# A change to a kernel

A Trainium2 kernel in Tile. Each change is traced through the code before it is run; then its result is given, and at the end why.

## The inputs

From the reference program:

~~~python
D_MODEL = 1024
BATCH = 1
SEQ = 512
DEPTH = 1
POOL_WINDOWS = (2, 4, 8, 16)
POOL_GROUPS = 4
POOL_W = D_MODEL // 2
POOL_GC = POOL_W // POOL_GROUPS
HEAD_DIM = 64
B_HEADS = 8
B_W = B_HEADS * HEAD_DIM
IDX_HEADS = 8
IDX_DIM = 32
DSA_TOPK = 256
C_HEADS = 8
C_KV_GROUPS = 2
C_W = C_HEADS * HEAD_DIM
KVW = C_KV_GROUPS * HEAD_DIM
CMP_LEN = 32
CMP_STRIDE = 16
SLC_LEN = 64
SLC_N = 16
WIN = 512
FORCE_BONUS = 1e4
N_BRANCH = 3
QBLK = 128
LN_EPS = 1e-5
NEG = -1e30
ALPHA = (2 * DEPTH) ** 0.25
BETA = (8 * DEPTH) ** -0.25
IN_WIDTHS = (POOL_W, POOL_W,
             B_W, HEAD_DIM, HEAD_DIM, B_W,
             IDX_HEADS * IDX_DIM, IDX_DIM, IDX_HEADS,
             C_W, KVW, KVW, KVW, KVW, KVW, KVW,
             C_HEADS * 3, C_W,
             N_BRANCH * D_MODEL)
N_IN = sum(IN_WIDTHS)
kernel_name = "hybrid_pool_dsa_nsa_deepnorm"
_drawn_inputs = setup_inputs
def setup_inputs(seed: int = 0) -> dict:
    key = jax.random.key(seed)
    ks = jax.random.split(key, 19)
    nrm = lambda k, shape, s: jax.random.normal(k, shape, jnp.float32) * s
    L, D = DEPTH, D_MODEL
    return {
        "x": nrm(ks[0], (BATCH, SEQ, D), 1.0),
        "w_in": nrm(ks[1], (L, D, N_IN), D ** -0.5),
        "b_in": nrm(ks[2], (L, N_IN), 0.02),
        "pool_w": nrm(ks[3], (L, POOL_GROUPS, POOL_GC, POOL_GC), POOL_GC ** -0.5),
        "pool_b": nrm(ks[4], (L, POOL_GROUPS, POOL_GC), 0.02),
        "pool_scale": 1.0 + nrm(ks[5], (L, POOL_W), 0.02),
        "cmp_pos_k": nrm(ks[6], (L, CMP_LEN, HEAD_DIM), 0.1),
        "cmp_pos_v": nrm(ks[7], (L, CMP_LEN, HEAD_DIM), 0.1),
        "cmp_w1_k": nrm(ks[8], (L, CMP_LEN * HEAD_DIM, HEAD_DIM), (CMP_LEN * HEAD_DIM) ** -0.5),
        "cmp_w2_k": nrm(ks[9], (L, HEAD_DIM, HEAD_DIM), HEAD_DIM ** -0.5),
        "cmp_w1_v": nrm(ks[10], (L, CMP_LEN * HEAD_DIM, HEAD_DIM), (CMP_LEN * HEAD_DIM) ** -0.5),
        "cmp_w2_v": nrm(ks[11], (L, HEAD_DIM, HEAD_DIM), HEAD_DIM ** -0.5),
        "w_proj_a": nrm(ks[12], (L, POOL_W, D), POOL_W ** -0.5 * BETA),
        "w_proj_b": nrm(ks[13], (L, B_W, D), B_W ** -0.5 * BETA),
        "w_proj_c": nrm(ks[14], (L, C_W, D), C_W ** -0.5 * BETA),
        "w_o": nrm(ks[15], (L, D, D), D ** -0.5 * BETA),
        "ln_g": 1.0 + nrm(ks[16], (L, D), 0.02),
        "ln_b": nrm(ks[17], (L, D), 0.02),
    }
def setup_inputs(seed=0):
    import zlib
    import numpy as np
    out = dict(_drawn_inputs(seed))
    spreads = {}
    factors = {'b_in': 8.0,
     'pool_b': 8.0,
     'pool_scale': 8.0,
     'cmp_pos_k': 8.0,
     'cmp_pos_v': 8.0,
     'cmp_w1_k': 8.0,
     'cmp_w2_k': 8.0,
     'cmp_w1_v': 4.354,
     'cmp_w2_v': 4.023,
     'w_proj_b': 3.043,
     'w_proj_c': 2.923,
     'ln_g': 2.86,
     'ln_b': 2.874}
    for name, (base, spread) in spreads.items():
        noise = np.random.default_rng([zlib.crc32(name.encode()), seed]).standard_normal(out[name].shape)
        drawn = base * np.exp(spread * noise) if base else spread * noise
        out[name] = __import__('jax').numpy.asarray(drawn.astype(out[name].dtype))
    for name, factor in factors.items():
        out[name] = (out[name] * factor).astype(out[name].dtype)
    return out
~~~

## The kernel

This version passes the check below.

~~~python
from contextlib import ExitStack
import concourse.bass as bass
import concourse.tile as tile
from concourse import mybir
from concourse._compat import with_exitstack
F32 = mybir.dt.float32
F32R = mybir.dt.float32r
BF = mybir.dt.bfloat16
F16 = mybir.dt.float16
AF = mybir.ActivationFunctionType
OP = mybir.AluOpType
AX = mybir.AxisListType
PSUM = bass.MemoryType.PSUM
S = 512
D = 1024
NT = S // 128
KT = D // 128
NEG = -1e30
MARK = -3e38
PSC = 2.0 ** 14
ALPHA = 2.0 ** 0.25
NV = 352
I_IQ, I_KK, I_CQ, I_KC, I_VC, I_CZ, I_BQ, I_BZ, I_AX, I_AZ, I_G = (
    1, 3, 5, 9, 10, 11, 15, 19, 23, 27, 31)
NTILES = I_G + 24
EARLY = (0, I_KK)
@with_exitstack
def trunk(ctx, tc, a, out, dbg=None):
    nc = tc.nc
    dbg = dbg or (lambda *_: None)
    cp = ctx.enter_context(tc.tile_pool(name="cp", bufs=1))
    bp = ctx.enter_context(tc.tile_pool(name="bp", bufs=1))
    sp = ctx.enter_context(tc.tile_pool(name="sp", bufs=2))
    pd = ctx.enter_context(tc.tile_pool(name="pd", bufs=2, space=PSUM))
    pm = ctx.enter_context(tc.tile_pool(name="pm", bufs=1, space=PSUM))
    pq = ctx.enter_context(tc.tile_pool(name="pq", bufs=3, space=PSUM))
    pv = ctx.enter_context(tc.tile_pool(name="pv", bufs=2, space=PSUM))
    BUFS = {"x": 8, "wst": 2, "wh": 2, "wl": 2, "s": 3, "p": 2, "pt": 2, "t": 19, "b": 6}
    def big(tag, name, dt=F32, shape=(128, 2, 512)):
        return bp.tile(list(shape), dt, tag=tag, name=name, bufs=BUFS[tag])
    def sm(name, n=8, bufs=4):
        return sp.tile([128, n], F32, tag=name, name=name, bufs=bufs)
    def dps(name):
        return pd.tile([128, 512], F32, tag="pd", name=name)
    def qps(name):
        return pq.tile([128, 512], F32, tag="pq", name=name)
    def mps(name):
        return pm.tile([128, 512], F32, tag="pm", name=name)
    def f(ap):
        return ap.bitcast(F32)
    def split(h, l, src):
        nc.scalar.activation(h, src, AF.Copy)
        nc.vector.tensor_sub(l, src, f(h))
    def mm3(ps, wh, wl, rh, rl, start, stop):
        nc.tensor.matmul(ps, wh, rh, start=start, stop=False)
        nc.tensor.matmul(ps, wh, rl, start=False, stop=False)
        nc.tensor.matmul(ps, wl, rh, start=False, stop=stop)
    def const(name):
        t = cp.tile(list(a[name].shape), F32, name=name)
        nc.sync.dma_start(t, a[name])
        return t
    POOL = [False]
    def load_w(src, n, tag="w"):
        st = big("wst", f"{tag}_st", F32, (128, 1024))
        h = big("wh", f"{tag}_h", F32R, (128, 1024))
        l = big("wl", f"{tag}_l", F32R, (128, 1024))
        with tc.high_priority():
            nc.sync.dma_start(st[:, :n], src)
            nc.scalar.activation(h[:, :n], st[:, :n], AF.Copy)
            eng = nc.gpsimd if POOL[0] else nc.vector
            eng.tensor_sub(l[:, :n], st[:, :n], f(h[:, :n]))
        return h, l
    xh = [big("x", f"xh{i}", F32R) for i in range(4)]
    xl = [big("x", f"xl{i}", F32R) for i in range(4)]
    early = {}
    xst = [big("pt", f"xst{i}", F32, (128, 4, 512)) for i in range(2)]
    def load_x(k):
        st = xst[k // 4][:, k % 4]
        dma = nc.sync.dma_start(st, a["xT"][:, k, :])
        split(xh[k // 2][:, k % 2, :], xl[k // 2][:, k % 2, :], st)
        return dma
    def load_early(i, c, n):
        if i not in early:
            early[i] = [big(t, f"w{i}{c}", d, (128, 1024)) for t, c, d in (
                ("s", "s", F32), ("t", "h", F32R), ("t", "l", F32R))]
        s = slice(c * 1024 // n, (c + 1) * 1024 // n)
        st, h, l = early[i]
        nc.sync.dma_start(st[:, s], a["wt"][i][:, s])
        split(h[:, s], l[:, s], st[:, s])
    bias = const("bias")
    with tc.high_priority():
        for k in "a01b23c4d567":
            if k in "abcd":
                load_early(EARLY["abcd".index(k) % 2], "abcd".index(k) // 2, 2)
            else:
                dma = load_x(int(k))
    ctx.enter_context(tc.issue_after(dma.ins))
    def X(part, k, s0=0, s1=S):
        return (xh, xl)[part][k // 2][:, k % 2, s0:s1]
    bhalf = cp.tile([128, NTILES], F32, name="bhalf")
    nc.vector.tensor_scalar(bhalf, bias, 0.5, None, op0=OP.mult)
    def dense(i, m=128, s0=0, ps=None):
        wh, wl = early[i][1:] if i in early else load_w(a["wt"][i], 1024, f"w{i}")
        ps = (ps or dps)(f"d{i}")
        n = S - s0
        for k in range(KT):
            w = slice(k * 128, k * 128 + m)
            mm3(ps[:m, :n], wh[:, w], wl[:, w], X(0, k, s0), X(1, k, s0), k == 0, k == KT - 1)
            yield
        return ps[:, :n], bias[:, i:i + 1]
    def hi(dst, src, b):
        nc.scalar.activation(dst, src, AF.Identity, bias=b)
    def lo(dst, src, b, h):
        nc.vector.scalar_tensor_tensor(dst, src, b, f(h), op0=OP.add, op1=OP.subtract)
    LOW, UPP = slice(0, 64), slice(64, 128)
    def keystack(name, ps, b, r):
        o = LOW if r == UPP else UPP
        kk = big("t", name, F32R)
        hi(kk[r, 0], ps[r], b[r])
        lo(kk[r, 1], ps[r], b[r], kk[r, 0])
        nc.gpsimd.tensor_copy(kk[o], f(kk[r]))
        return kk
    def keypair(g):
        ps, b = yield from dense(I_KK + g, ps=dps if g else qps)
        return [keystack(f"kk{g}{i}", ps, b, (LOW, UPP)[i]) for i in range(2)]
    def queries(i, name):
        ps, b = yield from dense(i)
        q = big("t", name, F32R)
        for hh, r, o in ((0, LOW, UPP), (1, UPP, LOW)):
            hi(q[r, hh], ps[r], b[r])
            lo(q[o, hh], ps[r], b[r], q[r, hh])
        return q
    VH = cp.tile([128, NT, 320], F16, name="vh")
    VL = cp.tile([128, NT, 320], F16, name="vl")
    IW = cp.tile([128, NT, 8], F32, name="iw")
    GS = cp.tile([128, NT, 24], F32, name="gs")
    vscale = cp.tile([128, 1], F32, name="vscale")
    yscale = cp.tile([128, 1], F32, name="yscale")
    ident = cp.tile([128, 128], F32, name="ident")
    def values():
        nc.sync.dma_start(ident, a["ident"])
        bve = big("b", "bve", F32, (128, NV))
        nc.sync.dma_start(bve, bass.AP(tensor=a["bve"].tensor, offset=a["bve"].offset, ap=[[0, 128], [1, NV]]))
        wv = []
        for c in range(4):
            st = big("ppss"[c], f"wvst{c}", F32, (128, 2, NV))
            h = big("t", f"wvh{c}", F32R, (128, 2, NV))
            l = big("t", f"wvl{c}", F32R, (128, 2, NV))
            with tc.high_priority():
                nc.sync.dma_start(st, a["wve"][:, 2 * c:2 * c + 2, :])
                split(h, l, st)
            wv.append((h, l))
        vv = [big("s", f"v32{i}", F32, (128, 2, NV)) for i in range(2)]
        mx = sm("vmx", NT, 1)
        for ts in ((0, 1, 2), (3,)):
            ps = {t: qps(f"ve{t}")[:, :NV] for t in ts}
            for k in range(KT):
                for t in ts:
                    mm3(ps[t], X(0, k, t * 128, t * 128 + 128), X(1, k, t * 128, t * 128 + 128),
                        wv[k // 2][0][:, k % 2, :], wv[k // 2][1][:, k % 2, :], k == 0, k == KT - 1)
                    yield
            for t in ts:
                v = vv[t // 2][:, t % 2]
                nc.vector.tensor_add(v, ps[t], bve)
                nc.vector.tensor_reduce(mx[:, t:t + 1], v[:, :320], AX.X, OP.max, apply_absolute_value=True)
            for t in ts:
                v = vv[t // 2][:, t % 2]
                nc.vector.tensor_scalar(IW[:, t], v[:, 320:328], 8 ** -0.5 * 32 ** -0.5, None, op0=OP.mult)
                nc.scalar.activation(GS[:, t], v[:, 328:352], AF.Tanh, scale=0.5)
        nc.vector.tensor_scalar(GS, GS, 1.0, PSC * 0.5, op0=OP.add, op1=OP.mult)
        VS.extend((vv, mx))
    VS = []
    def vscales():
        vv, mx = VS
        nc.vector.tensor_reduce(mx[:, :1], mx, AX.X, OP.max)
        vm = mps("vmt")[:, :128]
        nc.tensor.transpose(vm, mx[:, :1].to_broadcast([128, 128]), ident)
        e2 = sm("ve2", 1, 1)
        nc.vector.tensor_reduce(e2, vm, AX.X, OP.max)
        nc.vector.tensor_scalar(e2, e2, 2.0 ** -100, None, op0=OP.max)
        eb = sp.tile([128, 1], mybir.dt.uint32, name="eb", bufs=1)
        nc.vector.tensor_scalar(eb, e2.bitcast(mybir.dt.uint32), 0x7F800000, None, op0=OP.bitwise_and)
        nc.vector.reciprocal(vscale, eb.bitcast(F32))
        nc.vector.tensor_scalar(vscale, vscale, 2.0 ** 13, None, op0=OP.mult)
        nc.vector.tensor_scalar(yscale, eb.bitcast(F32), 2.0 ** -14 / PSC, None, op0=OP.mult)
        for i in range(2):
            t, v = slice(2 * i, 2 * i + 2), vv[i]
            nc.scalar.activation(VH[:, t], v[:, :, :320], AF.Copy, scale=vscale)
            nc.vector.scalar_tensor_tensor(VL[:, t], v[:, :, :320], vscale, VH[:, t], op0=OP.mult, op1=OP.subtract)
        yield
    KI = cp.tile([128, 512], F32R, name="ki")
    QI, KB, negm = [], [], {}
    def dsa_keys():
        ps, b = yield from dense(0, m=96, ps=qps)
        hi(KI[64:96], ps[64:96], b[64:96])
        lo(KI[96:128], ps[64:96], b[64:96], KI[64:96])
        nc.gpsimd.tensor_copy(KI[0:64], f(KI[64:128]))
        KB.append(keystack("kb", ps, b, LOW))
    def index_queries(i):
        ps, b = yield from dense(I_IQ + i, s0=128, ps=dps if i else qps)
        for hh in range(4):
            if hh % 2 == 0:
                q2 = big("t", f"qi{i}{hh}", F32R)
            q = q2[:, hh % 2, :384]
            r = [slice(32 * (hh ^ z), 32 * (hh ^ z) + 32) for z in range(4)]
            l, o = (r[2], r[3]) if hh % 2 == 0 else (r[3], r[2])
            nc.gpsimd.memset(f(q[o]), 0.0)
            hi(q[r[0]], ps[r[0]], b[r[0]])
            lo(q[l], ps[r[0]], b[r[0]], q[r[0]])
            nc.gpsimd.tensor_copy(q[r[1]], f(q[r[0]]))
            QI.append(q)
    def index_scores(j):
        n = (j + 1) * 128
        acc = cp.tile([128, n], F32, name=f"acc{j}")
        for h in range(8):
            ps = qps(f"is{j}{h}")[:, :n]
            nc.tensor.matmul(ps, QI[h][:, (j - 1) * 128:j * 128], KI[:, :n], start=True, stop=True)
            rel = big("b", "rel", F32, (128, 512))[:, :n]
            nc.scalar.activation(rel, ps, AF.Relu)
            if h == 0:
                nc.vector.tensor_scalar(acc, rel, IW[:, j, 0:1], None, op0=OP.mult)
            else:
                nc.vector.scalar_tensor_tensor(acc, rel, IW[:, j, h:h + 1], acc, op0=OP.mult, op1=OP.add)
            yield
        dg = acc[:, j * 128:n]
        nc.vector.tensor_add(dg, dg, cmask[:, 384:512])
        dbg(f"score{j}", acc)
        negm[j] = acc
    def topk_round(j):
        m8 = sm("m8", 8, 6)
        nc.vector.max(m8, negm[j])
        nc.vector.match_replace(negm[j], m8, negm[j], MARK)
    def topk_end(j):
        nc.vector.tensor_scalar(negm[j], negm[j], MARK, NEG, op0=OP.not_equal, op1=OP.mult)
        dbg(f"negm{j}", negm[j])
    KCH = cp.tile([128, 2, 32], F32R, name="kch")
    KCL = cp.tile([128, 2, 32], F32R, name="kcl")
    VC = [cp.tile([128, 2, 4, 64], BF, name=f"vc{p}") for p in range(3)]
    CP = {}
    def compress_in(i, nm):
        pos = const("pos" + nm)
        w1s = big("s", "w1s", F32, (128, 16, 64))
        w1h = big("t", "w1h", F32R, (128, 16, 64))
        w1l = big("t", "w1l", F32R, (128, 16, 64))
        nc.sync.dma_start(w1s, a["w1" + nm])
        split(w1h, w1l, w1s)
        ps, b = yield from dense(i)
        bk = big("s", "bk", F32, (128, 2, 31, 16))
        for g in range(2):
            r = (LOW, UPP)[g]
            for hf in range(2):
                nc.vector.scalar_tensor_tensor(
                    bk[64 * hf:64 * hf + 64, g],
                    ps[r, 16 * hf:16 * hf + 496].rearrange("p (n l) -> p n l", l=16), b[r],
                    pos[r, None, 16 * hf:16 * hf + 16].to_broadcast([64, 31, 16]),
                    op0=OP.add, op1=OP.add)
        bh = big("t", "bkh", F32R, (128, 62, 16))
        bl = big("t", "bkl", F32R, (128, 62, 16))
        split(bh, bl, bk.rearrange("p g n l -> p (g n) l"))
        CP[nm] = w1h, w1l, bh, bl
    def compress_mid(nm, m):
        w2s, w2h, w2l = (big("b", n, d, (64, m)) for n, d in (("w2s", F32), ("w2h", F32R), ("w2l", F32R)))
        nc.sync.dma_start(w2s, a["w2" + nm])
        split(w2h, w2l, w2s)
        w1h, w1l, bh, bl = CP[nm]
        ps = mps("cp" + nm)[:64, :62]
        for l in range(16):
            mm3(ps, w1h[:, l, :], w1l[:, l, :], bh[:, :, l], bl[:, :, l], l == 0, l == 15)
            if l % 4 == 3:
                yield
        th = sp.tile([64, 62], F32, name="th", bufs=1)
        nc.scalar.activation(th, ps, AF.Tanh, scale=0.5)
        z = big("b", "hz", F32, (64, 2, 4, 32))
        nc.vector.memset(z, 0.0)
        for g in range(2):
            c = slice(31 * g, 31 * g + 31)
            nc.vector.scalar_tensor_tensor(z[:, g, :, :31], th[:, None, c].to_broadcast([64, 4, 31]), 1.0,
                                           ps[:, None, c].to_broadcast([64, 4, 31]), op0=OP.add, op1=OP.mult)
        zh = big("b", "hth", F32R, (64, 2, 4, 32))
        zl = big("b", "htl", F32R, (64, 2, 4, 32))
        split(zh, zl, z)
        CP[nm] = zh, zl, w2h, w2l
    def compress_k():
        HH, HL, w2h, w2l = CP["k"]
        ps = mps("kc")[:, :64].rearrange("p (g n) -> p g n", g=2)
        mm3(ps, w2h, w2l, HH[:, :, 0, :], HL[:, :, 0, :], True, True)
        nc.scalar.activation(KCH, ps, AF.Copy, scale=0.5)
        nc.vector.scalar_tensor_tensor(KCL, ps, 0.5, f(KCH), op0=OP.mult, op1=OP.subtract)
        yield
    def compress_v():
        HH, HL, w2h, w2l = CP["v"]
        bmask = const("bmask")
        v32 = sp.tile([128, 2, 64], F32, name="vc32", bufs=1)
        ps = mps("vc")[:, :128].rearrange("p (g d) -> p g d", g=2)
        for g in range(2):
            mm3(ps[:, g], HH[:, g].rearrange("p r n -> p (r n)"), HL[:, g].rearrange("p r n -> p (r n)"),
                w2h, w2l, True, True)
        nc.vector.tensor_scalar(v32, ps, vscale, 0.5, op0=OP.mult, op1=OP.mult)
        for p in range(3):
            v1 = sp.tile([128, 2, 64], BF, name="vc1", bufs=2)
            nc.vector.tensor_copy(v1, v32)
            if p < 2:
                nc.vector.tensor_sub(v32, v32, v1)
            for g in range(2):
                nc.vector.tensor_mul(VC[p][:, g], v1[:, g, None, :].to_broadcast([128, 4, 64]),
                                     bmask[:, :, None].to_broadcast([128, 4, 64]))
        yield
    def silu2(i, dst):
        ps, b = yield from dense(i)
        nc.scalar.activation(dst, ps, AF.Tanh, scale=0.5, bias=bhalf[:, i:i + 1])
        nc.gpsimd.tensor_scalar(dst, dst, 1.0, 1.0, op0=OP.add, op1=OP.mult)
        nc.vector.scalar_tensor_tensor(dst, ps, b, dst, op0=OP.add, op1=OP.mult)
    class Unit:
        def __init__(self, nm, acc, j, Q, K, mask, vcol, gate, start):
            self.nm, self.acc, self.j, self.Q, self.K = nm, acc, j, Q, K
            self.mask, self.vcol, self.gate, self.start = mask, vcol, gate, start
            self.nsub = 1 if j < 2 else 2
            self.pt = None
        def front(self, u):
            nm, j, Q, K, gate = self.nm, self.j, self.Q, self.K, self.gate
            n, nk = (j + 1) * 128, j + 1
            nsub = self.nsub
            nh = 4 // nsub
            s = big("s", "s" + nm, F32, (128, nh, n))
            mx, den = sm("mx", 4), sm("den", 4)
            for i in range(nh):
                h = u * nh + i
                ps = qps("qk" + nm)[:, :n]
                q = Q[h // 2][:, h % 2, j * 128:(j + 1) * 128]
                nc.tensor.matmul(ps, q, K[:, 0, :n], start=True, stop=False)
                nc.tensor.matmul(ps, q, K[:, 1, :n], start=False, stop=True)
                nc.vector.tensor_tensor_reduce(s[:, i], ps, self.mask, 1.0, -3e38, OP.add, OP.max, mx[:, i:i + 1])
                yield
            nb = sm("nb", 4)
            nc.vector.tensor_scalar(nb[:, :nh], mx[:, :nh], -0.125, None, op0=OP.mult)
            for i in range(nh):
                nc.scalar.activation(s[:, i], s[:, i], AF.Exp, scale=0.125, bias=nb[:, i:i + 1],
                                     accum_out=den[:, i:i + 1])
            r = sm("r", 4)
            nc.vector.reciprocal(r[:, :nh], den[:, :nh])
            if gate is None:
                nc.vector.tensor_scalar(r[:, :nh], r[:, :nh], PSC, None, op0=OP.mult)
            else:
                nc.vector.tensor_mul(r[:, :nh], r[:, :nh], gate[:, u * nh:(u + 1) * nh])
            p = big("p", "p" + nm, F16, (128, 2, nh, n))
            for i in range(nh):
                nc.scalar.activation(p[:, 0, i], s[:, i], AF.Copy, scale=r[:, i:i + 1])
                self.last = nc.vector.scalar_tensor_tensor(p[:, 1, i], s[:, i], r[:, i:i + 1], p[:, 0, i],
                                                           op0=OP.mult, op1=OP.subtract)
            m = 2 * nh * nk
            if u == 0:
                self.pt = big("pt", "pt" + nm, F16, (128, nsub * m, 128))
            nc.sync.dma_start_transpose(self.pt[:, u * m:(u + 1) * m, :], p.rearrange("p z i n -> p (z i n)"))
        def back(self):
            if self.nsub == 1:
                pw = self.pt.rearrange("p (z s i k) t -> p z i k s t", z=2, s=2, i=2)
            else:
                pw = self.pt.rearrange("p (s z i k) t -> p z i k s t", s=2, z=2, i=2)
            start = self.start
            for k in range(self.j + 1):
                for z, v in ((0, VH), (0, VL), (1, VH)):
                    for hf in range(2):
                        nc.tensor.matmul(self.acc[64 * hf:64 * hf + 64], v[:, k, self.vcol:self.vcol + 64],
                                         pw[:, z, hf, k], start=start, stop=False, skip_group_check=True)
                    start = False
                yield
    def cmp_probs(g, Q):
        ps = mps("sc").rearrange("p (j h n) -> p j h n", j=4, h=4)
        for j in range(NT):
            yield
            for h in range(4):
                q = Q[h // 2][:, h % 2, j * 128:(j + 1) * 128]
                nc.tensor.matmul(ps[:, j, h, :], q, KCH[:, g, :], start=True, stop=False)
                nc.tensor.matmul(ps[:, j, h, :], q, KCL[:, g, :], start=False, stop=True)
        s = big("b", "cs", F32, (128, 4, 4, 32))
        for j in range(NT):
            nc.vector.tensor_add(s[:, j], ps[:, j], mcmp[:, j, None, :].to_broadcast([128, 4, 32]))
        sv = s.rearrange("p j h n -> p (j h) n")
        mx, den, r = sm("cmx", 16, 1), sm("cden", 16, 1), sm("cr", 16, 1)
        nc.vector.tensor_reduce(mx, sv, AX.X, OP.max)
        nc.vector.tensor_sub(sv, sv, mx[:, :, None].to_broadcast([128, 16, 32]))
        nc.scalar.activation(sv, sv, AF.Exp, scale=0.125)
        nc.vector.tensor_reduce(den, sv, AX.X, OP.add)
        nc.vector.reciprocal(r, den)
        rv = r.rearrange("p (j h) -> p j h", h=4)
        nc.vector.tensor_mul(rv, rv, GS[:, :, 12 * g:12 * g + 12:3])
        nc.vector.tensor_scalar(rv[:, 0], rv[:, 0], rowv, None, op0=OP.mult)
        nc.vector.tensor_mul(sv, sv, r[:, :, None].to_broadcast([128, 16, 32]))
        p = big("b", "cpp", F16, (128, 2, 512))
        s2 = s.rearrange("p j h n -> p (j h n)")
        nc.scalar.activation(p[:, 0], s2, AF.Copy)
        nc.vector.tensor_sub(p[:, 1], s2, p[:, 0])
        pt = sp.tile([128, 8, 128], F16, name="cpt", bufs=1)
        nc.sync.dma_start_transpose(pt, p.rearrange("p z n -> p (z n)"))
        return pt
    def cmp_av(acc, j, g, pt):
        for e in range(2):
            for z, vp in ((0, 0), (0, 1), (0, 2), (1, 0), (1, 1)):
                nc.tensor.matmul(acc[:, e, :], VC[vp][:, g, 2 * e:2 * e + 2, :].rearrange("p a d -> p (a d)"),
                                 pt[:, 4 * z + j, :], start=False, stop=False, skip_group_check=True)
    def finish(acc, j, Z, y):
        c = slice(j * 128, j * 128 + 128)
        nc.vector.scalar_tensor_tensor(y[:, :, c], acc, yscale, Z[:, :, c], op0=OP.mult, op1=OP.mult)
    def psum_acc(name):
        return pv.tile([128, 2, 128], F32, tag="pv", name=name)
    YA = []
    PL = {}
    def pool_setup():
        plw = big("b", "plw", F32, (128, 4, 128))
        nc.sync.dma_start(plw, a["pool_w"])
        pl = big("t", "plhl", F32R, (128, 2, 4, 128))
        split(pl[:, 0], pl[:, 1], plw)
        PL["w"] = pl
        for n in ("pool_b", "pool_scale", "rcnt"):
            PL[n] = const(n)
    def pool_x(g):
        w = 2 << g
        ps, b = yield from dense(I_AX + g)
        x0 = big("b", "x0", F32, (128, 512))
        nc.scalar.activation(x0, ps, AF.Identity, bias=b)
        cur = x0
        for i in range(g + 1):
            nxt = big("b", "xs", F32, (128, 512))
            sft = 1 << i
            nc.gpsimd.tensor_add(nxt[:, sft:], cur[:, sft:], cur[:, :S - sft])
            nc.gpsimd.tensor_copy(nxt[:, :sft], cur[:, :sft])
            cur = nxt
        e = sm("pe", 16, 1)
        nc.vector.tensor_mul(e[:, :w - 1], cur[:, :w - 1], PL["rcnt"][:, :w - 1])
        nc.vector.tensor_sub(e[:, :w - 1], e[:, :w - 1], x0[:, :w - 1])
        nc.vector.scalar_tensor_tensor(x0, cur, 1.0 / w, x0, op0=OP.mult, op1=OP.subtract)
        nc.vector.tensor_copy(x0[:, :w - 1], e[:, :w - 1])
        PL["x", g] = x0
    def pool_z(g):
        z = PL["z", g] = big("b", "za", F32, (128, 512))
        yield from silu2(I_AZ + g, z)
        nc.gpsimd.tensor_scalar(z, z, PL["pool_scale"][:, g:g + 1], 0.5, op0=OP.mult, op1=OP.mult)
    def pool_y(g):
        z = PL["z", g]
        ph, pl = big("b", "ph", F32R, (128, 512)), big("b", "pl", F32R, (128, 512))
        split(ph, pl, PL["x", g])
        ps = mps("pool")
        mm3(ps, PL["w"][:, 0, g], PL["w"][:, 1, g], ph, pl, True, True)
        yield
        nc.vector.scalar_tensor_tensor(z, ps, PL["pool_b"][:, g:g + 1], z, op0=OP.add, op1=OP.mult)
        if g % 2 == 0:
            YA.append((big("t", f"yah{g}", F32R), big("t", f"yal{g}", F32R)))
        split(YA[g // 2][0][:, g % 2], YA[g // 2][1][:, g % 2], z)
        dbg(f"ya{g}", z)
    M32 = []
    def gate_d(d, br):
        i = I_G + 3 * d + br
        ps, b = yield from dense(i)
        t = big("b", "tg", F32, (128, 512))
        nc.scalar.activation(t, ps, AF.Tanh, scale=0.5, bias=bhalf[:, i:i + 1])
        return t
    def branch_d(d, br, Y, t, dst):
        wh, wl = load_w(a["wp"][br, d], 512, f"wp{br}")
        ps = dps("pp")
        for e in range(4):
            w = slice(e * 128, e * 128 + 128)
            yh, yl = Y[e // 2]
            mm3(ps, wh[:, w], wl[:, w], yh[:, e % 2], yl[:, e % 2], e == 0, e == 3)
            yield
        nc.vector.scalar_tensor_tensor(dst, t, 1.0, ps, op0=OP.add, op1=OP.mult)
    tg, YS, MH, ML = {}, {}, [], []
    def merge_g(br, d):
        tg[br, d] = yield from gate_d(d, br)
    def merge(br, d):
        if d + 1 < KT:
            yield from merge_g(br, d + 1)
        t = tg[br, d]
        if br == 0:
            if d % 2 == 0:
                M32.append(big("t", f"m{d}"))
            yield from branch_d(d, 0, YA, t, M32[d // 2][:, d % 2])
        else:
            yield from branch_d(d, br, YS[br], t, t)
            m = M32[d // 2][:, d % 2]
            nc.gpsimd.tensor_add(m, m, t)
            if br == 1:
                if d == 0:
                    MH.extend(big("pt", f"mh{i}", F32R, (128, 4, 512)) for i in range(2))
                    ML.extend(big(t, f"ml{i}", F32R) for i, t in enumerate("sspp"))
                split(MH[d // 4][:, d % 4], ML[d // 2][:, d % 2], m)
                dbg(f"m{d}", m)
    def split_y(br, src):
        YS[br] = []
        for g in range(2):
            h, l = big("t", f"yh{br}{g}", F32R), big("t", f"yl{br}{g}", F32R)
            split(h, l, src[g])
            YS[br].append((h, l))
    kk, qc, qb, zc, zb, cpt = {}, {}, {}, {}, {}, {}
    YC, YB = [], []
    def gate(d, g, i, e, name):
        if e == 0:
            d[g] = big("t", name)
        yield from silu2(i, d[g][:, e])
    def f_kk(g):
        kk[g] = yield from keypair(g)
    def f_qc(g, e):
        q = yield from queries(I_CQ + 2 * g + e, f"cq{g}{e}")
        qc.setdefault(g, []).append(q)
    def f_qb(g, e):
        q = yield from queries(I_BQ + 2 * g + e, f"bq{g}{e}")
        qb.setdefault(g, []).append(q)
    def f_zc(g, e):
        yield from gate(zc, g, I_CZ + 2 * g + e, e, f"zc{g}")
    def f_zb(g, e):
        yield from gate(zb, g, I_BZ + 2 * g + e, e, f"zb{g}")
    def f_cp(g):
        cpt[g] = yield from cmp_probs(g, qc[g])
    def f_pool():
        pool_setup()
        return
        yield
    flags = set()
    class Stream:
        def __init__(self, items):
            self.items, self.cur, self.credit, self.done = list(items), None, 0.0, set()
        def step(self, n=1.0):
            self.credit += n
            while self.credit >= 1:
                if self.cur is None:
                    while self.items and isinstance(self.items[0], str) and self.items[0] in flags:
                        self.items.pop(0)
                    if not self.items or isinstance(self.items[0], str):
                        self.credit = 0
                        return False
                    self.key = self.items.pop(0)
                    self.cur = self.key[0](*self.key[1:])
                try:
                    next(self.cur)
                    self.credit -= 1
                except StopIteration:
                    self.cur = None
                    self.done.add((self.key[0].__name__, *(z for z in self.key[1:] if isinstance(z, int))))
            return True
        def until(self, *keys):
            while any(k not in self.done for k in keys):
                assert self.step(1.0), keys
        def rest(self):
            while self.step(1.0):
                pass
    cmask = const("cmask")
    ctx.enter_context(tc.manual_schedule(engines={mybir.EngineType.PE}))
    st = Stream([(dsa_keys,)])
    st2 = Stream([(f_kk, 0)])
    for n in (2, 1, 1, 1, 1, 1, 2):
        for _ in range(n):
            st.step()
        for _ in range(n):
            st2.step()
    Stream([(index_queries, 0), (f_qc, 0, 0), (index_queries, 1), (f_qc, 0, 1), (values,)]).rest()
    mcmp, rowv = const("mcmp"), const("rowv")
    POOL[0] = True
    F = Stream([(compress_in, I_KC, "k"), (vscales,), (compress_in, I_VC, "v"), (f_zc, 0, 0), (compress_mid, "k", 128),
                (f_zc, 0, 1), (compress_k,), (compress_mid, "v", 64), (f_qc, 1, 0), (compress_v,), (f_cp, 0),
                (f_qc, 1, 1), (f_kk, 1), (f_pool,), (pool_x, 0), (pool_z, 0), (pool_x, 1), (pool_z, 1), (pool_y, 0),
                (pool_x, 2), (pool_y, 1), (pool_z, 2), (pool_x, 3), (pool_y, 2), (pool_z, 3), (merge_g, 0, 0),
                (pool_y, 3), (f_zc, 1, 0), (f_zc, 1, 1), (f_cp, 1), "c0"] +
               [(merge, 0, d) for d in range(4)] +
               [(f_qb, 0, 0), (f_qb, 0, 1), (f_zb, 0, 0), (f_zb, 0, 1)] +
               [(merge, 0, d) for d in range(4, KT)] +
               [(merge_g, 2, 0), "c1", (f_qb, 1, 0), (f_qb, 1, 1), (f_zb, 1, 0), (f_zb, 1, 1)] +
               [(merge, 2, d) for d in range(KT)])
    ix = Stream([(index_scores, j) for j in (1, 2, 3)])
    while ix.step():
        F.step(1.5)
    rounds = [(topk_round, j) for _ in range(16) for j in (1, 2, 3)] + [(topk_end, j) for j in (1, 2, 3)]
    tkn = [0.0]
    def tk(n):
        tkn[0] += n
        while rounds and tkn[0] >= 1:
            tkn[0] -= 1
            fn, j = rounds.pop(0)
            fn(j)
    work = []
    for g in range(2):
        for j in (3, 2, 1, 0):
            for br in range(2):
                work.append(("c", g, j, br))
    for g in range(2):
        for j in range(NT):
            work.append(("b", g, j, 0))
    LAG = 2
    backs = []
    accs = {}
    nsub = 0
    def tick(n):
        F.step(n)
    def flush(limit):
        while backs and backs[0][0] <= limit:
            _, un, w = backs.pop(0)
            kind, g, j, br = w
            for _ in un.back():
                tick(RATE[kind] * 0.1)
            if kind == "b":
                F.until(("f_zb", g, 0), ("f_zb", g, 1))
                finish(un.acc, j, zb[g], YB[g])
            elif br == 1:
                F.until(("f_cp", g), ("compress_v",), ("f_zc", g, 0), ("f_zc", g, 1))
                cmp_av(un.acc, j, g, cpt[g])
                finish(un.acc, j, zc[g], YC[g])
                if j == 0:
                    flags.add(f"c{g}")
                    if g == 1:
                        split_y(2, YC)
    RATE = {"c": 11.0, "b": 10.0}
    for w in work:
        kind, g, j, br = w
        if kind == "c":
            if br == 0:
                accs[w[:3]] = psum_acc(f"yc{g}{j}")
            F.until(*([("f_kk", g)] if g else []), *([("f_qc", g, e) for e in range(2)] if g else []))
            if j == 3 and br == 0:
                YC.append(big("t", f"yc{g}"))
            gv = GS[:, j, :].rearrange("p (h b) -> p h b", b=3)
            un = Unit(f"c{g}{j}{br}", accs[w[:3]], j, qc[g], kk[g][br], cmask[:, (3 - j) * 128:],
                      64 + 128 * br + 64 * g, gv[:, 4 * g:4 * g + 4, 1 + br], br == 0)
        else:
            F.until(("f_qb", g, 0), ("f_qb", g, 1))
            if j == 0:
                YB.append(big("t", f"yb{g}"))
            if j:
                tk(100)
            un = Unit(f"b{g}{j}", psum_acc(f"yb{g}{j}"), j, qb[g], KB[0], cmask[:, 384:] if j == 0 else negm[j],
                      0, None, True)
        for u in range(un.nsub):
            for _ in un.front(u):
                tick(RATE[kind] * 0.6 / (4 // un.nsub))
            with tc.issue_after(un.last.ins):
                tk(2.3)
            nsub += 1
            tick(RATE[kind] * 0.15)
            flush(nsub - LAG)
        backs.append((nsub, un, w))
    flush(1000)
    F.rest()
    POOL[0] = False
    split_y(1, YB)
    R = Stream([(merge_g, 1, 0)] + [(merge, 1, d) for d in range(KT)])
    R.rest()
    lng, lnb = big("t", "lng", F32, (128, 1024)), big("t", "lnb", F32, (128, 1024))
    for t_, nme in ((lng, "ln_g"), (lnb, "ln_b")):
        nc.sync.dma_start(t_, bass.AP(tensor=a[nme].tensor, offset=a[nme].offset, ap=[[0, 128], [1, D]]))
    Zt = [big(t, f"z{i}", F32, (128, 1024)) for i, t in enumerate("tttt")]
    for t in range(NT):
        nc.sync.dma_start(Zt[t], a["x"][t * 128:(t + 1) * 128, :])
        nc.gpsimd.tensor_scalar(Zt[t], Zt[t], ALPHA, 1.0, op0=OP.mult, op1=OP.mult)
    for hf in range(2):
        WO = []
        for c in range(4):
            h, l = big("x", f"woh{hf}{c}", F32R), big("x", f"wol{hf}{c}", F32R)
            st = big("wst", "wo_st", F32)
            nc.sync.dma_start(st, a["wo"][hf, c])
            split(h, l, st)
            WO.append((h, l))
        for t in range(NT):
            ps = dps("wo")
            c = slice(t * 128, (t + 1) * 128)
            for k in range(KT):
                wh, wl = WO[k // 2]
                mm3(ps, MH[k // 4][:, k % 4, c], ML[k // 2][:, k % 2, c], wh[:, k % 2], wl[:, k % 2],
                    k == 0, k == KT - 1)
            z = Zt[t][:, hf * 512:(hf + 1) * 512]
            nc.vector.scalar_tensor_tensor(z, ps, 0.5, z, op0=OP.mult, op1=OP.add)
            if hf == 0:
                continue
            z = Zt[t]
            st = sm("bst", 12)
            for q in range(2):
                nc.vector.bn_stats(st[:, 6 * q:6 * q + 6], z[:, 512 * q:512 * q + 512])
            mv, ve, y, e = sm("mv", 2), sm("ve", 1), sm("rs", 1), sm("nw", 1)
            nc.vector.bn_aggr(mv, st)
            nc.vector.tensor_scalar(ve, mv[:, 1:2], 1e-5, None, op0=OP.add)
            nc.scalar.activation(y, ve, AF.Sqrt)
            nc.vector.reciprocal(y, y)
            nc.vector.tensor_mul(e, y, y)
            nc.vector.tensor_mul(e, e, ve)
            nc.vector.tensor_scalar(e, e, -0.5, 1.5, op0=OP.mult, op1=OP.add)
            nc.vector.tensor_mul(y, y, e)
            for q in range(2):
                c = slice(512 * q, 512 * q + 512)
                nc.vector.scalar_tensor_tensor(z[:, c], z[:, c], mv[:, 0:1], lng[:, c], op0=OP.subtract, op1=OP.mult)
            for q in range(2):
                c = slice(512 * q, 512 * q + 512)
                nc.vector.scalar_tensor_tensor(z[:, c], z[:, c], y, lnb[:, c], op0=OP.mult, op1=OP.add)
                nc.sync.dma_start(out[t * 128:(t + 1) * 128, c], z[:, c])
def layout(v):
    import numpy as np
    v = {k: np.asarray(x) for k, x in v.items()}
    x, w, b = v["x"][0], v["w_in"][0], v["b_in"][0]
    names = ["a_x", "a_z", "b_q", "b_k", "b_v", "b_z", "i_q", "i_k", "i_w", "c_q", "c_kc", "c_vc", "c_ks",
             "c_vs", "c_kw", "c_vw", "c_g", "c_z", "g"]
    widths = [512, 512, 512, 64, 64, 512, 256, 32, 8, 512, 128, 128, 128, 128, 128, 128, 24, 512, 3072]
    col, o = {}, 0
    for n, wd in zip(names, widths):
        col[n] = np.arange(o, o + wd)
        o += wd
    tiles = [np.concatenate([col["b_k"], col["i_k"], col["i_k"]])]
    tiles += np.split(col["i_q"], 2)
    for g in range(2):
        tiles.append(np.concatenate([col[n][64 * g:64 * g + 64] for n in ("c_ks", "c_kw")]))
    for n in ("c_q", "c_kc", "c_vc", "c_z", "b_q", "b_z", "a_x", "a_z"):
        tiles += np.split(col[n], len(col[n]) // 128)
    for d in range(8):
        tiles += [col["g"][1024 * br + 128 * d:1024 * br + 128 * d + 128] for br in range(3)]
    ix = np.stack(tiles)
    vi = np.concatenate([col[n] for n in ("b_v", "c_vs", "c_vw", "i_w", "c_g")])
    c = np.ascontiguousarray
    r = {
        "x": x,
        "xT": c(x.T.reshape(8, 128, S).transpose(1, 0, 2)),
        "wt": c(w.reshape(8, 128, -1)[:, :, ix].transpose(2, 1, 0, 3).reshape(NTILES, 128, 1024)),
        "bias": c(b[ix].T),
        "wve": c(w[:, vi].reshape(8, 128, NV).transpose(1, 0, 2)),
        "bve": c(b[vi]),
        "wp": c(np.stack([v[n][0] for n in ("w_proj_a", "w_proj_b", "w_proj_c")])
                .reshape(3, 4, 128, 8, 128).transpose(0, 3, 2, 1, 4).reshape(3, 8, 128, 512)),
        "wo": c(v["w_o"][0].reshape(4, 2, 128, 2, 512).transpose(3, 0, 2, 1, 4).reshape(2, 4, 128, 1024)),
        "pool_w": c(v["pool_w"][0].transpose(1, 0, 2)),
        "pool_b": c(v["pool_b"][0].T),
        "pool_scale": c(v["pool_scale"][0].reshape(4, 128).T),
        "ln_g": v["ln_g"][0], "ln_b": v["ln_b"][0],
    }
    for n in "kv":
        p = v["cmp_pos_" + n][0].T
        r["pos" + n] = c(np.concatenate([p, p]))
        r["w1" + n] = c(v["cmp_w1_" + n][0].reshape(2, 16, 64, 64).transpose(0, 2, 1, 3).reshape(128, 16, 64))
    r["w2k"] = c(np.concatenate([v["cmp_w2_k"][0]] * 2, 1))
    r["w2v"] = c(v["cmp_w2_v"][0])
    f4 = np.float32
    t = np.arange(128)
    r["cmask"] = np.concatenate([np.zeros((128, 384), f4), np.where(t[None] <= t[:, None], 0, NEG).astype(f4)], 1)
    r["ident"] = np.eye(128, dtype=f4)
    n = np.arange(32)
    tt = (np.arange(4)[None, :] * 128 + t[:, None])[:, :, None]
    r["mcmp"] = np.where((16 * n + 31 <= tt) & (n < 31), 0, NEG).astype(f4)
    r["rowv"] = (t >= 31).astype(f4)[:, None]
    r["bmask"] = (t[:, None] // 32 == np.arange(4)[None]).astype(f4)
    r["rcnt"] = c(np.broadcast_to((1.0 / np.arange(1, 17)).astype(f4), (128, 16)))
    return {k: c(x) for k, x in r.items()}
def kernel(**inputs):
    import concourse.bacc as _bacc
    from concourse.bass_utils import run_bass_kernel_spmd as _run
    nc = _bacc.Bacc("TRN2", target_bir_lowering=False, num_devices=1)
    arrays, args = {}, {}
    for name, v in layout(inputs).items():
        arrays[f"in_{name}_dram"] = v
        args[name] = nc.dram_tensor(f"in_{name}_dram", v.shape, mybir.dt.from_np(v.dtype), kind="ExternalInput").ap()
    out = nc.dram_tensor("out_0_dram", (S, D), F32, kind="ExternalOutput").ap()
    with tile.TileContext(nc, schedule_with_timeline_sim=True) as tc:
        trunk(tc, args, out)
    r = _run(nc, [arrays], core_ids=[0])
    return r.results[0]["out_0_dram"].reshape(1, S, D)
~~~

## The check

Each version is built for the chip and then run in the instruction-level simulator with its race detector on. The run must end, and the outputs must be finite and agree with the reference within bounds. A version can fail by a data race, a semaphore race, a deadlock, NaN or inf, wrong values, a read of memory that it has not written, or a refusal by the build. The simulator fills memory that was never written with NaN and refuses most reads of bytes that still belong to an earlier tile. Tile gives a tile its slot at its first write; tiles of one tag take their slots in the order in which the code first writes them, while other ready work may be reordered; a deadlock over slots is found when the kernel is built.

## Change 1, to the kernel above

~~~diff
--- before.py
+++ after.py
@@ -137,11 +137,8 @@
     vscale = cp.tile([128, 1], F32, name="vscale")
     yscale = cp.tile([128, 1], F32, name="yscale")
     ident = cp.tile([128, 128], F32, name="ident")
-    def values():
-        nc.sync.dma_start(ident, a["ident"])
-        bve = big("b", "bve", F32, (128, NV))
-        nc.sync.dma_start(bve, bass.AP(tensor=a["bve"].tensor, offset=a["bve"].offset, ap=[[0, 128], [1, NV]]))
-        wv = []
+    WV = []
+    def values_load():
         for c in range(4):
             st = big("ppss"[c], f"wvst{c}", F32, (128, 2, NV))
             h = big("t", f"wvh{c}", F32R, (128, 2, NV))
@@ -149,7 +146,11 @@
             with tc.high_priority():
                 nc.sync.dma_start(st, a["wve"][:, 2 * c:2 * c + 2, :])
                 split(h, l, st)
-            wv.append((h, l))
+            WV.append((h, l))
+    def values():
+        nc.sync.dma_start(ident, a["ident"])
+        bve = big("b", "bve", F32, (128, NV))
+        nc.sync.dma_start(bve, bass.AP(tensor=a["bve"].tensor, offset=a["bve"].offset, ap=[[0, 128], [1, NV]]))
         vv = [big("s", f"v32{i}", F32, (128, 2, NV)) for i in range(2)]
         mx = sm("vmx", NT, 1)
         for ts in ((0, 1, 2), (3,)):
@@ -157,7 +158,7 @@
             for k in range(KT):
                 for t in ts:
                     mm3(ps[t], X(0, k, t * 128, t * 128 + 128), X(1, k, t * 128, t * 128 + 128),
-                        wv[k // 2][0][:, k % 2, :], wv[k // 2][1][:, k % 2, :], k == 0, k == KT - 1)
+                        WV[k // 2][0][:, k % 2, :], WV[k // 2][1][:, k % 2, :], k == 0, k == KT - 1)
                     yield
             for t in ts:
                 v = vv[t // 2][:, t % 2]
@@ -173,7 +174,7 @@
     def vscales():
         vv, mx = VS
         nc.vector.tensor_reduce(mx[:, :1], mx, AX.X, OP.max)
-        vm = mps("vmt")[:, :128]
+        vm = qps("vmt")[:, :128]
         nc.tensor.transpose(vm, mx[:, :1].to_broadcast([128, 128]), ident)
         e2 = sm("ve2", 1, 1)
         nc.vector.tensor_reduce(e2, vm, AX.X, OP.max)
@@ -207,7 +208,7 @@
             nc.gpsimd.memset(f(q[o]), 0.0)
             hi(q[r[0]], ps[r[0]], b[r[0]])
             lo(q[l], ps[r[0]], b[r[0]], q[r[0]])
-            nc.gpsimd.tensor_copy(q[r[1]], f(q[r[0]]))
+            hi(q[r[1]], ps[r[0]], b[r[0]])
             QI.append(q)
     def index_scores(j):
         n = (j + 1) * 128
@@ -258,10 +259,13 @@
         bl = big("t", "bkl", F32R, (128, 62, 16))
         split(bh, bl, bk.rearrange("p g n l -> p (g n) l"))
         CP[nm] = w1h, w1l, bh, bl
-    def compress_mid(nm, m):
-        w2s, w2h, w2l = (big("b", n, d, (64, m)) for n, d in (("w2s", F32), ("w2h", F32R), ("w2l", F32R)))
+    def compress_w2(nm, m):
+        w2s = big("b", "w2s", F32, (64, m))
+        w2h, w2l = (cp.tile([64, m], F32R, name=n + nm) for n in ("w2h", "w2l"))
         nc.sync.dma_start(w2s, a["w2" + nm])
         split(w2h, w2l, w2s)
+        return w2h, w2l
+    def compress_mid(nm):
         w1h, w1l, bh, bl = CP[nm]
         ps = mps("cp" + nm)[:64, :62]
         for l in range(16):
@@ -279,19 +283,19 @@
         zh = big("b", "hth", F32R, (64, 2, 4, 32))
         zl = big("b", "htl", F32R, (64, 2, 4, 32))
         split(zh, zl, z)
-        CP[nm] = zh, zl, w2h, w2l
+        CP[nm] = zh, zl
     def compress_k():
-        HH, HL, w2h, w2l = CP["k"]
-        ps = mps("kc")[:, :64].rearrange("p (g n) -> p g n", g=2)
+        HH, HL, w2h, w2l = CP["k"] + W2[0]
+        ps = qps("kc")[:, :64].rearrange("p (g n) -> p g n", g=2)
         mm3(ps, w2h, w2l, HH[:, :, 0, :], HL[:, :, 0, :], True, True)
         nc.scalar.activation(KCH, ps, AF.Copy, scale=0.5)
         nc.vector.scalar_tensor_tensor(KCL, ps, 0.5, f(KCH), op0=OP.mult, op1=OP.subtract)
         yield
     def compress_v():
-        HH, HL, w2h, w2l = CP["v"]
+        HH, HL, w2h, w2l = CP["v"] + W2[1]
         bmask = const("bmask")
         v32 = sp.tile([128, 2, 64], F32, name="vc32", bufs=1)
-        ps = mps("vc")[:, :128].rearrange("p (g d) -> p g d", g=2)
+        ps = qps("vc")[:, :128].rearrange("p (g d) -> p g d", g=2)
         for g in range(2):
             mm3(ps[:, g], HH[:, g].rearrange("p r n -> p (r n)"), HL[:, g].rearrange("p r n -> p (r n)"),
                 w2h, w2l, True, True)
@@ -544,6 +548,8 @@
                 pass
     cmask = const("cmask")
     ctx.enter_context(tc.manual_schedule(engines={mybir.EngineType.PE}))
+    values_load()
+    W2 = [compress_w2("k", 128), compress_w2("v", 64)]
     st = Stream([(dsa_keys,)])
     st2 = Stream([(f_kk, 0)])
     for n in (2, 1, 1, 1, 1, 1, 2):
@@ -554,13 +560,14 @@
     Stream([(index_queries, 0), (f_qc, 0, 0), (index_queries, 1), (f_qc, 0, 1), (values,)]).rest()
     mcmp, rowv = const("mcmp"), const("rowv")
     POOL[0] = True
-    F = Stream([(compress_in, I_KC, "k"), (vscales,), (compress_in, I_VC, "v"), (f_zc, 0, 0), (compress_mid, "k", 128),
-                (f_zc, 0, 1), (compress_k,), (compress_mid, "v", 64), (f_qc, 1, 0), (compress_v,), (f_cp, 0),
-                (f_qc, 1, 1), (f_kk, 1), (f_pool,), (pool_x, 0), (pool_z, 0), (pool_x, 1), (pool_z, 1), (pool_y, 0),
-                (pool_x, 2), (pool_y, 1), (pool_z, 2), (pool_x, 3), (pool_y, 2), (pool_z, 3), (merge_g, 0, 0),
-                (pool_y, 3), (f_zc, 1, 0), (f_zc, 1, 1), (f_cp, 1), "c0"] +
+    F = Stream([(compress_in, I_KC, "k"), (vscales,), (compress_in, I_VC, "v"), (f_zc, 0, 0), (f_zc, 0, 1),
+                (compress_mid, "k"), (f_qc, 1, 0), (compress_mid, "v"), (compress_k,),
+                (f_qc, 1, 1), (f_pool,), (compress_v,), (f_cp, 0),
+                (pool_x, 0), (f_kk, 1), (pool_x, 1), (pool_z, 0), (f_zc, 1, 0), (pool_z, 1), (pool_y, 0), (pool_x, 2),
+                (pool_y, 1), (pool_z, 2), (f_cp, 1), (pool_x, 3), (f_zc, 1, 1), (pool_y, 2), (pool_z, 3),
+                (f_qb, 0, 0), (pool_y, 3), (merge_g, 0, 0), "c0"] +
                [(merge, 0, d) for d in range(4)] +
-               [(f_qb, 0, 0), (f_qb, 0, 1), (f_zb, 0, 0), (f_zb, 0, 1)] +
+               [(f_qb, 0, 1), (f_zb, 0, 0), (f_zb, 0, 1)] +
                [(merge, 0, d) for d in range(4, KT)] +
                [(merge_g, 2, 0), "c1", (f_qb, 1, 0), (f_qb, 1, 1), (f_zb, 1, 0), (f_zb, 1, 1)] +
                [(merge, 2, d) for d in range(KT)])
~~~

### Trace

1. The diff, hunk by hunk.
 - `values_load()` takes the `wve` loads and splits out of `values()`: tags "p", "p", "s", "s", and eight "t" tiles kept in `WV`.
 - `values()` reads `WV` instead of `wv`.
 - `vmt` moves from `mps` (tag "pm", 1 bank) to `qps` (tag "pq", 3 banks).
 - In `index_queries`, the copy into `q[r[1]]` becomes a ScalarE `hi`.
 - `compress_w2` puts `w2h`/`w2l` in pool `cp`; only `w2s` stays in tag "b".
 - `CP[nm]` shrinks to two entries, and `compress_k`/`compress_v` append `W2[...]`.
 - `kc` and `vc` move to `qps`.
 - `values_load()` and `W2 = [...]` run before `dsa_keys`.
 - The list of `F` is reordered, with `f_cp` 1 and `f_qb` (0,0) earlier.

2. Names and first writers. Does each moved read have its bytes? `WV` gets four pairs before the stream that runs `values`. `W2[0]` is `(w2h, w2l)` for "k", `W2[1]` for "v"; `CP["k"] + W2[0]` is a four-tuple, matching the unpack. `W2` is a local assigned before any generator body runs. Shapes (64,128) and (64,64) equal `w2k` and `w2v`. The `cp` names `w2hk`, `w2lk`, `w2hv`, `w2lv` are distinct. `ident` is loaded in `values`, before `vscales` reads it. All closed.

3. SBUF space, since `cp` grows by 2·512 + 2·256 = 1536 bytes.
 - `bp`: x 32768; wst, wh, wl 24576; s 12288; p 8192; pt 16384; t 19·4096 = 77824; b 6·2048 = 12288; sum 184320.
 - `cp`: about 19904 before, 21440 after.
 - `sp`: about 5152.
 - Total about 210912 against 224 − 16 = 208 KiB = 212992, the Trainium skill's SBUF figure.
 About 2 KiB remain, so the growth fits.

4. Tag "t" at the start. Can 19 slots jam now that `wvh`/`wvl` come first? Early `h`,`l` take 4, `WV` 8 (12), `kb` and two `kk` 3 (15), `index_queries` 0 two (17), `f_qc` one (18), `index_queries` 1 two (20). The 20th needs an early slot, and those are released by the dense products of tiles 0 and `I_KK`, earlier on the PE. After the four early releases 17 are live; `compress_in` "k" takes `w1h`, `w1l` to 19, and `bkh` waits for `WV` readers in `values`, also earlier on the PE. No cycle here.

5. Staging at the start. `wvst2` takes the third "s" slot; `wvst3` waits for an early `st`, freed by its split, which needs no PE work. `w2s` twice in "b" goes free after its split. Then `vv` takes two "s" slots after the staging. Closed.

6. The `hi(q[r[1]], ps[r[0]], b[r[0]])` line. Input, bias and output are 32 partitions starting at multiples of 32. The result is the same F32R rounding of ps + b that was copied before, so the values do not move. ScalarE may read PSUM. `lo` on VectorE reads the same bank, and the same-tile bank access between ScalarE and VectorE is serialized by Tile, so the collision that the Trainium skill's PSUM page warns of does not arise. `q[r[1]]` is disjoint from `r[0]`, `l` and `o`, so all four quadrants are written.

7. PSUM moves. Does `qps` jam with the `qk` or `is` tiles? Those are produced and consumed before their `yield`, so a `vmt`, `kc` or `vc` between yields waits only for reads already issued. `values` holds three "pq" banks, but its stream runs alone. The two `start=True` groups in `vc` are sequential and complete, in disjoint columns; the first group's data survive the second's bit clear, as the Trainium skill states for `first_mm`. Closed.

8. Order of dependencies in `F`. `compress_k` follows mid "k"; `compress_v` follows mid "v" and `vscales`; `f_cp` 0 follows `compress_k`; `f_pool` precedes every `pool_x`; each `pool_y(g)` follows `pool_x(g)` and `pool_z(g)`; `f_cp` 1 follows both `f_qc` 1. The `until` keys of the "c" units for group 0 and group 1 lie before "c0"; `f_qb` (0,1) and `f_zb` of group 0 lie after it, and `f_qb` and `f_zb` of group 1 after "c1", when the flags are already set. No assert falls.

9. `cpt` has `bufs=1`. Does `f_cp` 1 now come before the last `cmp_av` of group 0? Steps in `F` up to it: 8+1+8+8+8+4+8+4+1+8+1+4 = 63, then x0 8, kk 8, x1 8, z0 8, zc 8, z1 8, y0 1, x2 8, y1 1, z2 8 = 129. Group 0 gives about 36 + 12·8.25 + 22 = 157 steps. So the second transpose is traced before `cmp_av` for low `j` of group 0, and must wait for the first `cpt`'s readers. A cycle through `cpt` itself would need PE work ahead of those readers to need the new `cpt`; only `cmp_av` of group 1 reads it. Other ready transposes and loads on the sync queue may be scheduled ahead of it. What stays held meanwhile is `cpp` in tag "b".

10. Tag "b" with `cpp` held, six slots.
 - After `pool_z` 2: `x0`(2), `za`(2).
 - `f_cp` 1: plus `cs`, `cpp` = 4; `cs` then goes.
 - `pool_x` 3: `x0`(2), `za`(2), `cpp`, `x0`(3), two `xs` = 6; the later `xs` reuse freed ones.
 - `pool_y` 2: `x0`(2), `za`(2), `x0`(3), `cpp`, `ph`, `pl` = 6.
 - `pool_z` 3 and `pool_y` 3: `x0`(3), `za`(3), `cpp`, `ph`, `pl` = 5; then `tg`.
 Earlier, `pool_y` 0 holds `x0`(0), `x0`(1), `za`(0), `za`(1), `ph`, `pl` = 6. During the compress stage, two `hth`/`htl` pairs plus `hz` are 5. It fits exactly, and nothing waits on later PE work.

11. Tag "t" before "c0": `kb` 1, `kk` 4, `qc` 4, `zc` 2, `plhl` 1, the `YA` tiles 4, `yc0` 1, the early `qb00` 1 = 18 of 19. Before mid "k": 9 + 8 + `zc0` = 18. After "c0": group 0's five go, then `yc1`, `qb01`, `zb0` and four `m` tiles bring it to 19, the same set as before. At `split_y(2)`, `kk`, `qc` and `zc` of group 1 are free as well. No jam.

12. Weighing. No value changes, and every moved read has an earlier writer. The riskiest new access is the second `cpt` write while group 0 still reads the first; its slot wait orders it, and the six "b" slots still carry the held `cpp`. Remaining doubt lies in exact fits of "b" and in SBUF space. The forecast is that it passes.

Verdict before the run: it passes the check (chance of passing: 84 in 100).

### Result

The version passed the check.

## Why change 1 passed

A near version deadlocked:

~~~text
DeadlockException: Deadlock detected!
Tile cpt_2062 (needed by I-2063, InstDmaTransposeAnt from kernel.py::398) is waiting for a slot of tag 'cpt' (without tag= or offset=, a tile's tag is its name) of pool 'sp' (bufs=1); all of that tag's slots are held by cpt_1238.
Tile wp0_h_2485 (needed by I-2488, InstActivation from kernel.py::69) is waiting for a slot of tag 'wh' of pool 'bp' (bufs=2); all of that tag's slots are held by w15_h_2323, w34_h_2420.
Tile ph_2309 (needed by I-2311, InstActivation from kernel.py::52) is waiting for a slot of tag 'b' of pool 'bp' (bufs=6); all of that tag's slots are held by cpp_2059, tg_2234, x0_1790, x0_2126, za_1896, za_2236.
[cut]
~~~

From that version to this one:

~~~diff
--- before.py
+++ after.py
@@ -565,6 +565,6 @@
                 (f_qc, 1, 1), (f_pool,), (compress_v,), (f_cp, 0),
                 (pool_x, 0), (f_kk, 1), (pool_x, 1), (pool_z, 0), (f_zc, 1, 0), (pool_z, 1), (pool_y, 0), (pool_x, 2),
-                (f_zc, 1, 1), (pool_y, 1), (pool_z, 2), (f_cp, 1), (pool_x, 3), (merge_g, 0, 0), (pool_z, 3), (pool_y, 2),
-                (f_qb, 0, 0), (pool_y, 3), "c0"] +
+                (pool_y, 1), (pool_z, 2), (f_cp, 1), (pool_x, 3), (f_zc, 1, 1), (pool_y, 2), (pool_z, 3),
+                (f_qb, 0, 0), (pool_y, 3), (merge_g, 0, 0), "c0"] +
                [(merge, 0, d) for d in range(4)] +
                [(f_qb, 0, 1), (f_zb, 0, 0), (f_zb, 0, 1)] +
~~~

The change moves `(f_cp, 1)` ahead of the last pool items. Its transpose needs `cpt` (`bufs=1`), still held for group 0's `cmp_av`, so `cpp` keeps one of tag "b"'s six slots. The PE runs in traced order, so pool work issued before those `cmp_av` calls must fit in the other five.

The printed order `(pool_x, 3), (f_zc, 1, 1), (pool_y, 2), (pool_z, 3), (f_qb, 0, 0), (pool_y, 3), (merge_g, 0, 0)` does fit. At `pool_y` 2 the holders are `cpp`, two `x0`, one `za`, `ph` and `pl`: six. `x0` 2, `za` 2, `ph` and `pl` are all freed by the work of `pool_y` 2, so `pool_y` 3 needs five (`cpp`, `x0` 3, `za` 3, `ph` and `pl`), and `tg` comes afterwards.

The near version put `(merge_g, 0, 0), (pool_z, 3)` before `(pool_y, 2)`. Its message lists exactly `cpp_2059`, `tg_2234`, two `x0` and two `za`, with `ph_2309` waiting, and `cpt_2062` waiting on `cpt_1238`. `tg` is freed only by a later `merge`, `x0` 2 and `za` 2 only by the blocked `pool_y` 2, and `cpp` only by the blocked transpose. The `wh` wait is likely a consequence. By count, undoing only one of the two moves would still leave `pl` without a slot (not run).

The rule comes from the code's `bufs` and the message.

On a chip. No chip run of this version is shown, and a pass in the simulator leaves that open.

The trace in hindsight. The forecast was right. Steps 9 and 10 decided it: step 9 found that `cpt` delays the second transpose and keeps `cpp` held, and step 10 counted the six "b" slots in the printed order. Recounted, 63, 129, 157, 184320, 210912 and the "b" peaks agree. Step 11's total of 19 is right, but "group 0's five go, then" gives 18 − 5 + 7 = 20 as listed; `plhl`, finished after `pool_y` 3, goes too and makes it 19. The result settles step 12's doubts about the exact fit of "b" and about SBUF space: the build found room for both.

To carry over. When items of an interleaved work list are reordered, recount the slots of each shared tag at every item, including tiles held by an operation that waits for a one-buffer tile whose readers come later in a fixed PE order.
